# A change to a kernel

A Trainium2 kernel in raw Bass. Each change is traced through the code before it is run; then its result is given, and at the end why.

## The inputs

From the reference program:

~~~python
D_MODEL = 1024
BATCH = 1
SEQ = 256
DEPTH = 1
CHUNK = 64
Q_BLOCK = 128
HEAD_DIM = 64
N_HEADS_A = 8
N_HEADS_B = 8
N_IDX_HEADS = 8
IDX_DIM = 64
MAX_SELECTED_KEYS = 256
ROT_DIM = HEAD_DIM // 4
ROPE_THETA = 500000.0
N_EXPERTS = 32
TOP_K = 4
D_EXPERT = D_MODEL
SWIGLU_LIMIT = 7.0
SWIGLU_ALPHA = 1.702
EXPERT_BLOCK = 256
RMS_EPS = 1e-6
PROJ_WIDTHS = (N_HEADS_A * HEAD_DIM, HEAD_DIM, HEAD_DIM, N_IDX_HEADS * IDX_DIM, IDX_DIM, N_IDX_HEADS, N_HEADS_B * HEAD_DIM, N_HEADS_B * HEAD_DIM, N_HEADS_B * HEAD_DIM, D_MODEL, D_MODEL)
D_PROJ = sum(PROJ_WIDTHS)
kernel_name = 'hybrid_dsa_stickbreak_moe_block'
_drawn_inputs = setup_inputs
def setup_inputs(seed: int = 0) -> dict:
    key = jax.random.key(seed)
    ks = jax.random.split(key, 16)
    def normal(k, shape, scale):
        return jax.random.normal(k, shape, jnp.float32) * scale
    L = DEPTH
    wa = N_HEADS_A * HEAD_DIM
    wb = N_HEADS_B * HEAD_DIM
    return {
        'x': normal(ks[0], (BATCH, SEQ, D_MODEL), 1.0),
        'norm_mix_g': 1.0 + normal(ks[1], (L, D_MODEL), 0.02),
        'w_in': normal(ks[2], (L, D_MODEL, D_PROJ), D_MODEL ** -0.5),
        'q_norm_g': 1.0 + normal(ks[3], (L, HEAD_DIM), 0.02),
        'k_norm_g': 1.0 + normal(ks[4], (L, HEAD_DIM), 0.02),
        'w_proj_a': normal(ks[5], (L, wa, D_MODEL), wa ** -0.5),
        'w_proj_b': normal(ks[6], (L, wb, D_MODEL), wb ** -0.5),
        'w_out': normal(ks[7], (L, D_MODEL, D_MODEL), D_MODEL ** -0.5),
        'norm_ffn_g': 1.0 + normal(ks[8], (L, D_MODEL), 0.02),
        'w_router': normal(ks[9], (L, D_MODEL, N_EXPERTS), D_MODEL ** -0.5),
        'b_router': normal(ks[10], (L, N_EXPERTS), 0.01),
        'w_gate_up': normal(ks[11], (L, N_EXPERTS, D_MODEL, 2 * D_EXPERT), D_MODEL ** -0.5),
        'b_gate_up': normal(ks[12], (L, N_EXPERTS, 2 * D_EXPERT), 0.01),
        'w_down': normal(ks[13], (L, N_EXPERTS, D_EXPERT, D_MODEL), D_EXPERT ** -0.5),
        'b_down': normal(ks[14], (L, N_EXPERTS, D_MODEL), 0.01),
    }
def setup_inputs(seed=0):
    import zlib
    import numpy as np
    out = dict(_drawn_inputs(seed))
    spreads = {}
    factors = {'q_norm_g': 7.078, 'k_norm_g': 5.212, 'b_gate_up': 8.0, 'b_down': 8.0}
    for name, (base, spread) in spreads.items():
        noise = np.random.default_rng([zlib.crc32(name.encode()), seed]).standard_normal(out[name].shape)
        drawn = base * np.exp(spread * noise) if base else spread * noise
        out[name] = jnp.asarray(drawn.astype(out[name].dtype))
    for name, factor in factors.items():
        out[name] = (out[name] * factor).astype(out[name].dtype)
    return out
~~~

## The kernel

This version passes the check below. Parts that the changes do not touch are left out, as marked.

~~~python
from contextlib import ExitStack
import numpy as np
import concourse.bass as bass
from concourse import mybir
F32 = mybir.dt.float32
BF16 = mybir.dt.bfloat16
I32 = mybir.dt.int32
U32 = mybir.dt.uint32
ALU = mybir.AluOpType
ACT = mybir.ActivationFunctionType
AX_X = mybir.AxisListType.X
P = 128
D = 1024
KC = D // P
SEQ = 256
TB = SEQ // P
# ... lines 17 to 24 left out
NE = 32
TOPK = 4
SLOTS = 64
GU, DN = 4, 2
TURNS = GU + DN
PLACES = 12
HALVED = (10, 11)
BREAK = 16
OB = SEQ // SLOTS - 1
# ... lines 34 to 36 left out
ALPHA = 1.702
# ... lines 38 to 44 left out
C_ID, C_SLOT, C_ADM, C_CAUSAL, C_OFF, C_EYE = 0, 128, 256, 768, 1152, 1156
# ... lines 46 to 49 left out
def shape_constants():
# ... lines 51 to 59 left out
    for b in range(TB):
        t = b * P + p
        key = np.arange(SEQ)[None, :]
        c[:, C_ADM + b * SEQ:C_ADM + (b + 1) * SEQ] = np.where(key < (t // CHUNK + 1) * CHUNK, 0.0, NEG)
# ... lines 64 to 67 left out
    ang = np.arange(SEQ, dtype=np.float32)[:, None] * freq[None, :]
# ... lines 69 to 75 left out
    c[:, C_EYE:C_EYE + NE] = (p % NE == np.arange(NE)[None, :]) & (p < 3 * NE)
    return c
def hybrid_block(nc, x, norm_mix_g, w_in, q_norm_g, k_norm_g, w_proj_a, w_proj_b, w_out,
                 norm_ffn_g, w_router, b_router, w_gate_up, b_gate_up, w_down, b_down, consts, out):
    with ExitStack() as ctx:
        def sb(name, shape, dt=F32):
            return ctx.enter_context(nc.sbuf_tensor(name, shape, dt))
        def sem(name):
            return ctx.enter_context(nc.semaphore(name))
# ... lines 85 to 102 left out
        wide_router = once[:, 832:832 + KC * NE + P - NE]
# ... lines 104 to 111 left out
        OBT = sb("OBT", [P, NP2, SEQ])
        bias3 = sb("bias3", [3 * NE, 2 * FF], BF16)
        BG = norm_pair[:, 0:2048]
        WR = wide_router[:, 0:KC * NE].rearrange("p (k e) -> p k e", k=KC)
# ... lines 116 to 134 left out
        gm = hTf = gflat[:, 0:512]
        u1 = tu = actb = gflat[:, 512:1024]
        act_fours = actb.rearrange("p (j h) -> p h j", h=4)
        sg, ysb = gflat[:, 1024:1536], gflat[:, 1536:2048]
        hT = hTf.rearrange("p (c r s) -> p c r s", c=4, r=2)
        ofl = cst[:, C_ADM:C_OFF]
        GT = ofl[:, 0:256]
        OH = ofl[:, 256:384].rearrange("p (b s) -> p b s", b=TB)
        PG = ofl[:, 384:640].rearrange("p (b s) -> p b s", b=TB)
        RK = ofl[:, 640:704].rearrange("p (e b) -> p e b", b=TB)
        GE = ofl[:, 704:768].rearrange("p (e b) -> p e b", b=TB)
        rkc, gtc = ofl[:, 768:770], ofl[:, 770:772]
# ... lines 147 to 152 stand in the diff
        EX = obf[:, 656:720].rearrange("p (b e) -> p b e", b=TB)
        GPAD = obf[:, 720:976].rearrange("p (b e) -> p b e", b=TB)
        AS = sb("AS", [P, TB, NE], BF16)
        before, every = tab[:, 0, :], tab[:, 1, :]
        CNT = sb("CNT", [P, 1], I32)
        SELE = sb("SELE", [3 * NE, SLOTS], BF16)
        ONEB = sb("ONEB", [3 * NE, SLOTS], BF16)
        ident = cst[:, C_ID:C_ID + P]
# ... lines 161 to 164 left out
        adm = cst[:, C_ADM:C_ADM + TB * SEQ].rearrange("p (b s) -> p b s", b=TB)
# ... lines 166 to 170 left out
        eye3 = cst[0:3 * NE, C_EYE:C_EYE + NE]
        Pp = ctx.enter_context(nc.psum_tensor("Pp", [P, 2, 512], F32))
        Ap = ctx.enter_context(nc.psum_tensor("Ap", [P, 4, 512], F32))
        Bp = ctx.enter_context(nc.psum_tensor("Bp", [P, 2, 512], F32))
        Gps, Ups, Yps, Tps = Pp[:, 0, :], Pp[:, 1, :], Bp[:, 0, :], Bp[:, 1, :]
        Rps = Bp[:, 0, 0:3 * NE].rearrange("p (z e) -> p z e", z=3)
        in_c, in_id, in_v, in_b, in_r = (sem(n) for n in ("in_c", "in_id", "in_v", "in_b", "in_r"))
        y_zero, in_bd = sem("y_zero"), sem("in_bd")
        in_x = [sem(f"in_x{b}") for b in range(TB)]
        unit_in = [sem(f"unit_in{u}") for u in range(14)]
        first_lo, first_hi = sem("first_lo"), sem("first_hi")
        place_full = [sem(f"place_full{i}") for i in range(PLACES)]
        gu_used, dn_used = sem("gu_used"), sem("dn_used")
        in_gp, g_pr = sem("in_gp"), sem("g_pr")
        v_chain = sem("v_chain")
        a_chain = sem("a_chain")
        g_chain = sem("g_chain")
        bias_ok, a_bsp, v_bsp = sem("bias_ok"), sem("a_bsp"), sem("v_bsp")
        in_g, p_half, m_gn, a_gn = sem("in_g"), sem("p_half"), sem("m_gn"), sem("a_gn")
        a_sq, v_ms, p_rt, v_xr = sem("a_sq"), sem("v_ms"), sem("p_rt"), sem("v_xr")
        g_tab, g_wr, v_hs = sem("g_tab"), sem("g_wr"), sem("v_hs")
        m_xt, a_xt, v_xt = sem("m_xt"), sem("a_xt"), sem("v_xt")
        m_half, a_half = sem("m_half"), sem("a_half")
        v_roti, v_rota = sem("v_roti"), sem("v_rota")
        m_ti, v_ti, m_ta, v_ta = sem("m_ti"), sem("v_ti"), sem("m_ta"), sem("v_ta")
        m_sc, a_relu, v_sum = sem("m_sc"), sem("a_relu"), sem("v_sum")
        m_lg, v_lg, a_ex, v_pr = sem("m_lg"), sem("v_lg"), sem("a_ex"), sem("v_pr")
        m_pt, v_pt, m_pv, v_pv = sem("m_pt"), sem("v_pt"), sem("m_pv"), sem("v_pv")
        m_bz, a_bl, v_bs = sem("m_bz"), sem("a_bl"), sem("v_bs")
        m_bc, v_ba, a_bp, m_bv, a_bo = sem("m_bc"), sem("v_ba"), sem("a_bp"), sem("m_bv"), sem("a_bo")
        a_sig, m_mg, v_mg, m_wo = sem("a_sig"), sem("m_mg"), sem("v_mg"), sem("m_wo")
        m_lr, v_tk, a_ge, v_as, m_rk, v_rk = (sem(n) for n in ("m_lr", "v_tk", "a_ge", "v_as", "m_rk", "v_rk"))
        m_g, a_g, v_gp = sem("m_g"), sem("a_g"), sem("v_gp")
        m_g0, d_x0, gu_first = sem("m_g0"), sem("d_x0"), sem("gu_first")
        d_oh, m_ga, d_xt, m_gu = sem("d_oh"), sem("m_ga"), sem("d_xt"), sem("m_gu")
        a_xg, m_tx = sem("a_xg"), sem("m_tx")
        d_gm, a_sg, d_act, m_ht, d_ht = sem("d_gm"), sem("a_sg"), sem("d_act"), sem("m_ht"), sem("d_ht")
        d_loc, d_pg = sem("d_loc"), sem("d_pg")
        m_gt, a_gt, m_y, a_y = sem("m_gt"), sem("a_gt"), sem("m_y"), sem("a_y")
        o_full, o_pe, o_dve, o_act, o_loc = (sem(n) for n in ("o_full", "o_pe", "o_dve", "o_act", "o_loc"))
        m_end, v_out, a_out, outs = sem("m_end"), sem("v_out"), sem("a_out"), sem("outs")
# ... lines 212 to 230 left out
        def dn_src(e, s):
            return w_down[0, e, s * 4 * P:(s + 1) * 4 * P, :].rearrange("(p h) n -> p (h n)", h=4)
        def two_slots(i):
            return slot(2 * i, 0, 4096)
# ... lines 235 to 240 stand in the diff
            return sum(by_rows(i) for i in range(e + 1))
        def features(t, k):
            return t[:, (k // 4) * 512:(k // 4 + 1) * 512].rearrange("p (m j h) -> p m h j", m=2, h=2)[:, (k % 4) // 2, k % 2, :]
# ... lines 244 to 250 stand in the diff
        block = ctx.enter_context(nc.Block())
        @block.sync
        def _(sp):
            for b in range(TB):
                sp.dma_start(X[:, b, :], x[0, b * P:(b + 1) * P, :]).then_inc(in_x[b], 16)
            sp.dma_start(ident, consts[:, C_ID:C_ID + P]).then_inc(in_id, 16)
            def load_first_unit():
                dst, src = units[0][0]
                sp.dma_start(dst[:, 0:4, :], src[:, 0:4, :]).then_inc(first_lo, 16)
                sp.dma_start(dst[:, 4:KC, :], src[:, 4:KC, :]).then_inc(first_hi, 16)
            def load_unit(u):
# ... lines 262 to 268 stand in the diff
                if u >= 3:
                    sp.wait_ge(m_half, 4 if u == 3 else 2 if u == 4 else 2 * (u - 1))
                if u:
                    load_unit(u)
# ... lines 273 to 283 left out
                    load_unit(u + 6)
                if u == 4:
                    sp.dma_start(gpair[:, :].rearrange("p (s h) -> p s h", h=2),
                                 norm_ffn_g[0].rearrange("(s p h) -> p s h", p=P, h=2)).then_inc(in_gp, 16)
# ... lines 288 to 294 stand in the diff
                    sp.wait_ge(m_gu, e0 + 1)
                elif i < TURNS - 1:
                    sp.wait_ge(dn_used, e0 * (DN - 1) + i - GU + 1)
# ... lines 298 to 304 stand in the diff
            sp.wait_ge(v_pv, 2)
            sp.wait_ge(a_bo, NP2)
            for turn in range(1, 4):
                load(turn)
            sp.wait_ge(m_mg, KC)
            load(4)
            load(5)
            load(6)
            sp.wait_ge(y_zero, 1)
            for hf in range(2):
                sp.dma_start(ysb[64 * hf:64 * hf + NE, :], b_down[0, :, hf * 512:(hf + 1) * 512]).then_inc(in_bd, 16)
            load(7)
            sp.wait_ge(bias_ok, 2)
            load_half(10, 0)
            load_half(11, 0)
# ... lines 320 to 323 left out
            load_half(10, 1)
            sp.wait_ge(m_rk, TB)
            load_half(11, 1)
            sp.wait_ge(gu_first, 1)
            load_half(PLACES, 0)
            released(PLACES)
            load_half(PLACES, 1)
            for turn in range(PLACES + 1, TURNS * BREAK + PLACES):
                released(turn)
                load(turn)
            sp.wait_ge(v_rk, 1)
            most = sp.value_load(CNT[0:1, 0:1], min_val=0, max_val=SEQ)
            with sp.If(most > SLOTS):
                for turn in range(TURNS * BREAK, TURNS * BREAK + PLACES):
                    sp.wait_ge(place_full[turn % PLACES], full_count(turn))
                with sp.Fori(0, NE) as e:
                    sp.wait_ge(o_pe, e * (6 * OB) + 1)
                    for d in range(GU):
                        sp.dma_start(places[d], gu_src(e, d)).then_inc(o_full, 16)
                    for s in range(DN):
                        sp.dma_start(places[GU + s], dn_src(e, s)).then_inc(o_full, 16)
# ... lines 345 to 353 stand in the diff
            sp.wait_ge(outs, 64)
        @block.gpsimd
        def _(pool):
            nc.gpsimd.memset(mhalf[:, :], -0.5).then_inc(p_half, 1)
# ... lines 358 to 361 left out
            nc.gpsimd.memset(wide_router[:, KC * NE:], 0.0)
# ... lines 363 to 374 left out
            nc.gpsimd.tensor_tensor(WR[:, :, :], WR[:, :, :], g_neg.unsqueeze(2).to_broadcast([P, KC, NE]), ALU.mult)\
# ... lines 376 to 381 left out
        def _(pe):
            mm, tr = nc.tensor.matmul, nc.tensor.transpose
# ... lines 384 to 392 left out
            def token_half(u, b, n):
                if b == 0:
                    pe.wait_ge(unit_in[u], 16 * len(units[u]))
                bank = half_bank()
                for k in range(KC):
                    last = mm(bank[:, 0:n], XT[:, k, b * P:(b + 1) * P], uview(u, n)[:, k, :],
                              start=k == 0, stop=k == KC - 1)
                close_half(last)
            def column_half(u, hf):
                if hf == 0:
                    pe.wait_ge(unit_in[u], 16)
                bank = half_bank()
                for t in range(2):
                    for k in range(KC):
                        c = (2 * hf + t) * P
                        last = mm(bank[:, t * SEQ:(t + 1) * SEQ], uview(u)[:, k, c:c + P], XT[:, k, :],
# ... lines 409 to 412 left out
            tr(Bp[:, 1, 0:2 * KC], gst[:, :], ident[0:2 * KC, 0:2 * KC]).then_inc(m_gn, 1)
            for b in range(TB):
                pe.wait_ge(v_xr, b + 1)
                for i in range(2):
                    for k in range(4 * i, 4 * i + 4):
                        last = tr(Ap[:, 2 * b + i, (k % 4) * P:(k % 4 + 1) * P], XR[:, b, k * P:(k + 1) * P], ident)
                    last.then_inc(m_xt, 1)
            def first_half(b):
                bank = half_bank()
                for k in range(KC):
# ... lines 423 to 430 left out
                    last = mm(bank, XT[:, k, b * P:(b + 1) * P], uview(0)[:, k, :], start=k == 0, stop=k == KC - 1)
# ... lines 432 to 437 left out
            def query_key_transposes(q0, kbank):
                for b in range(TB):
                    for j in range(NP2):
                        tr(Ap[:, q0 + j // 2, (j % 2) * SEQ + b * P:(j % 2) * SEQ + (b + 1) * P],
                           TM[:, b, (QI if q0 == 0 else QA) + j * P:][:, 0:P], ident)
                    last = tr(kbank[:, b * P:(b + 1) * P], KD[:, b, 0:P] if q0 == 0 else KD[:, b, P:2 * P], ident)
                return last
            pe.wait_ge(v_roti, 1)
            query_key_transposes(0, Ap[:, 2, :]).then_inc(m_ti, 1)
            def head_products(qT, kT, b, base, nk):
                for j in range(NP2):
                    for r in range(2):
                        h = slice(64 * r, 64 * r + 64)
                        if nk == SEQ:
                            dst = Ap[:, 2 * r + j // 2, (j % 2) * SEQ:(j % 2 + 1) * SEQ]
                        else:
                            dst = Ap[:, base + r, j * P:(j + 1) * P]
                        last = mm(dst, qT[h, j, b * P:(b + 1) * P], kT[h, 0:nk], start=True, stop=True)
                return last
            def b_logits(p):
                if p >= 1:
                    pe.wait_ge(a_bo, p)
                for r in range(2):
                    h = slice(64 * r, 64 * r + 64)
                    mm(Bp[:, r, 0:SEQ], KBT[h, p, 0:P], QBT[h, p, :], start=True, stop=False, skip_group_check=True)
                for r in range(2):
                    h = slice(64 * r, 64 * r + 64)
                    last = mm(Bp[:, r, SEQ:384], KBT[h, p, P:SEQ], QBT[h, p, P:SEQ], start=False, stop=False,
                              skip_group_check=True)
                last.then_inc(m_bz, 1)
            def b_sums(p):
                pe.wait_ge(v_bs, p + 1)
                for r in range(2):
                    mm(Bp[:, r, 0:384], lneg, SPt[:, r, :], start=False, stop=False, skip_group_check=True)
                    last = mm(Bp[:, r, P:SEQ], oneg, SPt[:, r, SEQ:384], start=False, stop=True,
                              skip_group_check=True)
                last.then_inc(m_bc, 1)
            def b_values(p):
                pe.wait_ge(a_bp, p + 1)
                for r in range(2):
                    c = slice((2 * p + r) * HD, (2 * p + r + 1) * HD)
                    mm(Bp[64 * r:64 * r + 64, 0, 0:SEQ], VBt[:, 0, c], ET[:, r, 0:SEQ], start=True, stop=False,
# ... lines 480 to 506 left out
            head_products(QIT, KIT, 1, 0, SEQ).then_inc(m_sc, 1)
# ... lines 508 to 519 left out
            head_products(QAT, KAT, 1, 0, SEQ).then_inc(m_lg, 1)
# ... lines 521 to 548 left out
            for c in range(KC):
# ... lines 550 to 553 left out
                for ab, (u, o) in enumerate(((10, OAT), (11, OBT))):
                    pe.wait_ge(unit_in[u], 16)
                    for j in range(NP2):
                        last = mm(Pp[:, c % 2, ab * SEQ:(ab + 1) * SEQ], urows(u)[:, j, c * P:(c + 1) * P],
                                  o[:, j, :], start=j == 0, stop=j == NP2 - 1)
                last.then_inc(m_mg, 1)
            def out_projection(b, hf, c0=0, c1=KC):
                for c in range(c0, c1):
                    if b == 0 and hf == 0:
# ... lines 563 to 565 left out
                    last = mm(Ap[:, 2 * b + hf, :], XT[:, c, b * P:(b + 1) * P],
                              urows(12 + c // 4)[:, c % 4, hf * 512:(hf + 1) * 512], start=c == 0, stop=c == KC - 1)
                if c1 == KC:
                    last.then_inc(m_wo, 1)
            def turn_h(b, i):
                pe.wait_ge(v_hs, 2 * b + i + 1)
                bank = Bp[:, i, :] if b == 0 else Ap[:, i, :]
                for k in range(4 * i, 4 * i + 4):
                    last = tr(bank[:, (k % 4) * P:(k % 4 + 1) * P], X[:, b, k * P:(k + 1) * P], ident)
                last.then_inc(m_xt, 1)
            def router_products(b, i):
                pe.wait_ge(a_xt, 9 + 2 * b + i)
                for k in range(4 * i, 4 * i + 4):
                    last = mm(Pp[:, 0, b * P:(b + 1) * P], XT[:, k, b * P:(b + 1) * P],
                              wide_router[:, k * NE:k * NE + P],
# ... lines 581 to 596 left out
            mm(Rps[:, 0, :], before, AS[:, 0, :], start=True, stop=True, skip_group_check=True).then_inc(m_rk, 1)
            router_products(1, 0)
            turn_h(1, 1)
            def gather_first(b, r):
                for k in range(4 * r, 4 * r + 4):
                    last = mm(first_tokens(r)[:, k % 4, :], features(X[:, b, :], k), OH[:, b, :],
                              start=b == 0 and k == 0, stop=b == 1, skip_group_check=True)
                return last
            def biases():
                for q in range(4):
                    mm((Gps, Ups)[q // 2][64 * (q % 2):64 * (q % 2) + 64, :], SELE[:, :],
# ... lines 608 to 611 left out
            mm(Rps[:, 1, :], every, AS[:, 0, :], start=False, stop=False, skip_group_check=True)
            mm(Rps[:, 2, :], every, AS[:, 0, :], start=False, stop=False, skip_group_check=True)
            gather_first(0, 1)
            pe.wait_ge(v_as, 2)
            mm(Rps[:, 1, :], before, AS[:, 1, :], start=False, stop=True, skip_group_check=True)
            mm(Rps[:, 2, :], every, AS[:, 1, :], start=False, stop=True, skip_group_check=True).then_inc(m_rk, 1)
# ... lines 618 to 622 left out
            gather_first(1, 1).then_inc(m_ga, 1)
            def turn_first_gates():
                pe.wait_ge(v_gp, 1)
                for b in range(TB):
                    last = tr(Yps[:, b * P:(b + 1) * P], GPAD[:, b, :], ident)
                last.then_inc(m_g, 1)
            def gather(out_bank):
                for k in range(KC):
                    for b in range(TB):
                        last = mm(out_bank[:, at_slots(k):at_slots(k) + SLOTS], features(X[:, b, :], k), OH[:, b, :],
                                  start=b == 0, stop=b == 1)
                return last
            def gather_rows(out_bank):
                for b in range(TB):
                    for r in range(2):
                        last = mm(out_bank[64 * r:64 * r + 64, :], OH[:, b, :], X[:, b, r * 512:(r + 1) * 512],
                                  start=b == 0, stop=b == 1, skip_group_check=True)
                return last
            def turn_rows(e):
                pe.wait_ge(a_xg, row_gathers(e))
                for c in range(4):
                    last = tr(Tps[:, c * P:(c + 1) * P], features(xg, c), ident)
                last.then_inc(m_tx, 1)
            def gate_up(w, k):
                for q in range(4):
# ... lines 648 to 671 stand in the diff
                pe.wait_ge(place_full[turn % PLACES], full_count(turn))
                return places[turn % PLACES]
            def gather_expert(e):
                pe.wait_ge(d_oh, e + 2)
                if by_rows(e):
                    gather_rows(Tps).then_inc(m_ga, 1)
                else:
                    gather(Tps).then_inc(m_ga, 1)
            def add_h():
                for b in range(TB):
                    for hf in range(2):
                        mm(Ap[:, 2 * b + hf, :], ident, X[:, b, hf * 512:(hf + 1) * 512], start=False, stop=False,
                           skip_group_check=True)
            def scatter_expert(e):
                pe.wait_ge(a_y, e + 1)
                pe.wait_ge(a_gt, e + 1)
                for b in range(TB):
                    scatter(b)
            def overflow():
                with pe.Fori(0, NE) as e:
                    with pe.Fori(0, OB) as j:
                        n = e * OB + j
                        pe.wait_ge(o_dve, n * 5 + 1)
                        gather(Tps).then_inc(o_pe, 1)
                        pe.wait_ge(o_dve, n * 5 + 2)
                        pe.wait_ge(o_full, e * (TURNS * 16) + TURNS * 16)
                        biases()
                        for k in range(KC):
                            last = gate_up(places[k // 2][:, (k % 2) * 2048:(k % 2 + 1) * 2048], k)
                        last.then_inc(o_pe, 1)
                        pe.wait_ge(o_dve, n * 5 + 4)
                        turn_act().then_inc(o_pe, 1)
                        pe.wait_ge(o_dve, n * 5 + 5)
                        for s in range(DN):
                            last = down(places[GU + s], s)
                        last.then_inc(o_pe, 1)
                        turn_gates().then_inc(o_pe, 1)
                        pe.wait_ge(o_act, n * 3 + 3)
                        for b in range(TB):
# ... lines 711 to 717 stand in the diff
                    biases()
                else:
                    pe.wait_ge(d_x0, 1)
                for k in range(KC):
# ... lines 722 to 728 stand in the diff
                    if k == KC - 1:
# ... lines 730 to 735 stand in the diff
                    gather_expert(e + 1)
                if e == 0:
                    pe.wait_ge(a_g, 1)
                    pe.wait_ge(in_bd, 32)
                    for b in range(TB):
                        scatter(b, start=True)
                elif e != BREAK:
                    scatter_expert(e - 1)
                pe.wait_ge(d_act, e + 1)
                turn_act().then_inc(m_ht, 1)
                if e + 1 < NE and by_rows(e + 1):
                    turn_rows(e + 1)
                if e == NE - 6:
                    add_h()
                pe.wait_ge(d_pg, e + 1)
# ... lines 751 to 757 stand in the diff
            scatter_expert(BREAK - 1)
            pe.wait_ge(v_rk, 1)
            most = pe.value_load(CNT[0:1, 0:1], min_val=0, max_val=SEQ)
            with pe.If(most > SLOTS):
# ... lines 762 to 773 stand in the diff
            chain = [0]
            def link(ins):
                chain[0] += 1
                ins.then_inc(v_chain, 1)
# ... lines 778 to 817 left out
            for b in range(TB):
                dve.wait_ge(m_xt, 2 * b + 2)
                V.tensor_tensor(XT[:, 4:KC, b * P:(b + 1) * P], Ap[:, 2 * b + 1, :].rearrange("p (k t) -> p k t", k=4),
# ... lines 821 to 839 left out
            V.tensor_copy(QIT, Ap[:, 0:2, :].rearrange("p a (j t) -> p (a j) t", j=2))
            V.tensor_copy(KIT, Ap[:, 2, 0:SEQ]).then_inc(v_ti, 1)
# ... lines 842 to 881 left out
            def mask_logits(b, nk, src, count):
                dve.wait_ge(m_lg, count)
                L = W1[:, 0:NH * nk].rearrange("p (h s) -> p h s", h=NH)
                link(V.tensor_tensor(L, src, MB[:, b:b + 1, 0:nk].to_broadcast([P, NH, nk]), ALU.add))
# ... lines 886 to 906 left out
            def out_of_bank(sem_, count, dst, src, done):
                dve.wait_ge(sem_, count)
                V.tensor_copy(dst, src).then_inc(done, 1)
            index_scores(1, SEQ, 1)
            dve.wait_ge(m_ta, 1)
            V.tensor_copy(QAT[:, :, :], Ap[:, 2:4, :].rearrange("p a (j t) -> p (a j) t", j=2))
            V.tensor_copy(KAT[:, :], Bp[:, 0, 0:SEQ]).then_inc(v_ta, 1)
            select_keys(1, SEQ)
            index_scores(0, P, 2)
            b_softplus(0)
            mask_logits(1, SEQ, Ap[:, :, :].rearrange("p a (j s) -> p (a j) s", j=2), 1)
# ... lines 918 to 920 left out
            normalise(SEQ, 1)
            b_argument(1)
            out_of_bank(m_pt, 1, W2, Ap[:, :, :].rearrange("p a n -> p (a n)"), v_pt)
            b_softplus(2)
            b_argument(2)
            out_of_bank(m_pv, 1, OAT[:, :, P:SEQ], Ap[:, 0, :].rearrange("p (j q) -> p j q", j=NP2), v_pv)
            mask_logits(0, P, Ap[:, 2:4, :].rearrange("p a (j s) -> p (a j) s", j=NP2), 2)
# ... lines 928 to 930 left out
            out_of_bank(m_pt, 2, W2[:, 0:1024], Ap[:, 0:2, :].rearrange("p a n -> p (a n)"), v_pt)
            out_of_bank(m_pv, 2, OAT[:, :, 0:P], Ap[:, 2, :].rearrange("p (j q) -> p j q", j=NP2), v_pv)
# ... lines 933 to 942 left out
            V.memset(ysb, 0.0).then_inc(y_zero, 1)
            def add_residual(b, hf):
                dve.wait_ge(m_wo, 2 * b + hf + 1)
                h = X[:, b, hf * 512:(hf + 1) * 512]
                V.tensor_tensor(h, h, Ap[:, 2 * b + hf, :], ALU.add).then_inc(v_hs, 1)
                dve.wait_ge(v_hs, 2 * b + hf + 1)
            def sum_squares(b, hf):
                h = X[:, b, hf * 512:(hf + 1) * 512]
                link(V.tensor_tensor_reduce(gm, h, h, 1.0, 0.0, ALU.mult, ALU.add, sm[:, 2 * b + hf:2 * b + hf + 1]))
# ... lines 952 to 956 left out
            def route(b):
                dve.wait_ge(m_lr, b + 1)
                link(V.scalar_tensor_tensor(out=LGT[:, b, :], in0=Pp[:, 0, b * P:b * P + NE], scalar=nrm[:, b:b + 1],
# ... lines 960 to 972 left out
            def gates(b):
# ... lines 974 to 977 left out
                V.tensor_scalar(GPAD[:, b, 0:NE], EX[:, b, :], sm[:, 6 + b:7 + b], None, ALU.mult)
                V.tensor_scalar(GPAD[:, b, 64:64 + NE], EX[:, b, :], sm[:, 6 + b:7 + b], None, ALU.mult)
# ... lines 980 to 1011 left out
            def take_tokens():
                for r in range(2):
                    last = V.tensor_tensor(xT[:, :, r, :], Tps.rearrange("p (c r s) -> p c r s", c=4, r=2)[:, :, r, :],
                                           gpair[:, 4 * r:4 * r + 4].unsqueeze(2).to_broadcast([P, 4, SLOTS]), ALU.mult)
                return last
            def select_expert(e):
                dve.wait_ge(m_ga, e)
                select_slots(RK[:, e, :]).then_inc(d_oh, 1)
            def spread_expert(e):
                if e:
                    dve.wait_ge(m_gt, e)
                spread_gates(RK[:, e, :], GE[:, e, :]).then_inc(d_pg, 1)
            def take_first():
                for r, (taken, done) in enumerate(((m_g0, d_x0), (m_ga, d_xt))):
# ... lines 1026 to 1029 left out
            def take_expert(e):
                if by_rows(e):
                    dve.wait_ge(m_tx, row_gathers(e))
                else:
                    dve.wait_ge(m_ga, e + 1)
# ... lines 1035 to 1041 stand in the diff
                dve.wait_ge(d_loc, e * 2 + 1)
                V.scalar_tensor_tensor(out=tu, in0=u1, scalar=1.0, in1=gm, op0=ALU.add, op1=ALU.mult)\
                    .then_inc(d_loc, 1)
                dve.wait_ge(d_loc, e * 2 + 2)
                dve.wait_ge(a_sg, e + 1)
                V.tensor_tensor(actb, tu, sg, ALU.mult).then_inc(d_act, 1)
            def turned_expert(e):
                dve.wait_ge(m_ht, e + 1)
                V.tensor_copy(hTf, Yps).then_inc(d_ht, 1)
            def overflow():
                dve.wait_ge(m_gt, BREAK)
                with dve.Fori(0, NE) as e:
                    with dve.Fori(0, OB) as j:
# ... lines 1055 to 1066 left out
                        V.tensor_scalar(gm, Gps, LIMIT, None, ALU.min).then_inc(o_dve, 1)
                        V.tensor_scalar(u1, Ups, LIMIT, -LIMIT, ALU.min, ALU.max).then_inc(o_loc, 1)
                        dve.wait_ge(o_loc, n * 3 + 2)
                        V.scalar_tensor_tensor(out=tu, in0=u1, scalar=1.0, in1=gm, op0=ALU.add, op1=ALU.mult)\
# ... lines 1071 to 1073 left out
                        V.tensor_tensor(actb, tu, sg, ALU.mult).then_inc(o_dve, 1)
                        dve.wait_ge(o_pe, n * 6 + 4)
                        V.tensor_copy(hTf, Yps).then_inc(o_dve, 1)
            def expert(e):
                spread_expert(e)
                if e + 1 < NE and e + 1 != BREAK:
                    select_expert(e + 1)
                swiglu_expert(e)
                turned_expert(e)
                if e + 1 < NE and e + 1 != BREAK:
                    take_expert(e + 1)
            dve.wait_ge(g_pr, 1)
            take_first()
            for b in range(TB):
                last = gates(b)
            last.then_inc(v_gp, 1)
            dve.wait_ge(v_gp, 1)
            for e in range(BREAK):
                expert(e)
            dve.wait_ge(v_rk, 1)
            most = dve.value_load(CNT[0:1, 0:1], min_val=0, max_val=SEQ)
            with dve.If(most > SLOTS):
# ... lines 1096 to 1103 stand in the diff
        @block.scalar
        def _(act):
            A = nc.scalar.activation
            nh = [0]
            def evacuate(*parts):
                act.wait_ge(m_half, nh[0] + 1)
                bank = Pp[:, nh[0] % 2, :]
                for i, (dst, a, n, scale) in enumerate(parts):
                    src = bank[:, a:a + n]
                    if len(dst.shape) == 3:
                        src = src.rearrange("p (j t) -> p j t", t=dst.shape[2])
                    ins = A(dst, src, ACT.Copy, scale=scale)
# ... lines 1116 to 1120 left out
            A(XR[:, 1, :], X[:, 1, :], ACT.Square, accum_out=sm[:, 1:2]).then_inc(a_sq, 1)
            act.wait_ge(m_gn, 1)
            A(gains[:, :], Bp[:, 1, 0:2 * KC], ACT.Copy, scale=-0.5).then_inc(a_gn, 1)
            act.wait_ge(a_gn, 1)
            for b in range(TB):
                act.wait_ge(m_xt, 2 * b + 1)
                for k in range(4):
                    A(XT[:, k, b * P:(b + 1) * P], Ap[:, 2 * b, k * P:(k + 1) * P], ACT.Copy,
                      scale=g_mix[:, k:k + 1]).then_inc(a_xt, 1)
# ... lines 1130 to 1134 left out
            A(bias3[:, :], BG[0:3 * NE, :], ACT.Copy).then_inc(a_bsp, 1)
# ... lines 1136 to 1138 left out
            A(bias3[64:96, :], BG[64:96, :], ACT.Copy).then_inc(a_bsp, 1)
            evacuate((TM[:, 0, QA:QA + 512], 0, 512, 1.0))
            A(bias3[32:64, :], BG[32:64, :], ACT.Copy).then_inc(a_bsp, 1)
# ... lines 1142 to 1144 left out
            A(bias3[64:96, :], BG[64:96, :], ACT.Copy).then_inc(bias_ok, 1)
            def relu(b, n, count):
                act.wait_ge(m_sc, count)
                A(W1[:, 0:n], Ap[:, 0:n // 512, :].rearrange("p a n -> p (a n)"), ACT.Relu).then_inc(a_relu, 1)
            def b_log(p):
                act.wait_ge(m_bz, p + 1)
                A(ET, Bp[:, :, 0:384], ACT.Abs).then_inc(a_chain, 1)
                act.wait_ge(a_chain, 2 * p + 1)
                A(ET, ET, ACT.Exp, scale=-1.0).then_inc(a_chain, 1)
                act.wait_ge(a_chain, 2 * p + 2)
                A(ET, ET, ACT.Ln, bias=1.0).then_inc(a_bl, 1)
            def b_exp(p):
                act.wait_ge(v_ba, p + 1)
                A(ET, NT, ACT.Exp).then_inc(a_bp, 1)
            def b_out(p):
                act.wait_ge(m_bv, p + 1)
                A(OBT[:, p, :], Bp[:, 0, 0:SEQ], ACT.Copy).then_inc(a_bo, 1)
            def a_exp(nk, count):
                act.wait_ge(v_lg, count)
                for h in range(NH):
                    A(W1[:, h * nk:(h + 1) * nk], W1[:, h * nk:(h + 1) * nk], ACT.Exp, bias=sm[:, 8 + h:9 + h],
                      accum_out=sm[:, 80 + h:81 + h]).then_inc(a_ex, 1)
            def gate_half(u, hf):
                ab, c = (u - 6) // 2, 4 * ((u - 6) % 2) + 2 * hf
# ... lines 1169 to 1183 left out
            a_exp(SEQ, 1)
# ... lines 1185 to 1201 left out
            for i in range(4):
                gi = G[:, 2 * i:2 * i + 2, :, :].rearrange("p c r t -> p (c r t)")
                A(gi, gi, ACT.Sigmoid).then_inc(a_sig, 1)
            for b in range(TB):
                for i in range(2):
                    act.wait_ge(m_xt, 5 + 2 * b + i)
                    bank = Bp[:, i, :] if b == 0 else Ap[:, i, :]
                    A(XT[:, 4 * i:4 * i + 4, b * P:(b + 1) * P], bank.rearrange("p (k t) -> p k t", k=4), ACT.Copy)\
                        .then_inc(a_xt, 1)
            for b in range(TB):
                act.wait_ge(v_tk, b + 1)
                A(EX[:, b, :], EX[:, b, :], ACT.Exp).then_inc(a_ge, 1)
            act.wait_ge(m_g, 1)
            A(GT, Bp[:, 0, 0:SEQ], ACT.Copy).then_inc(a_g, 1)
            def expert(e):
                act.wait_ge(d_gm, e + 1)
                A(sg, gm, ACT.Sigmoid, scale=ALPHA).then_inc(a_sg, 1)
                if e + 1 < NE and by_rows(e + 1):
                    act.wait_ge(m_ga, e + 2)
                    A(xg, Tps, ACT.Copy).then_inc(a_xg, 1)
                act.wait_ge(m_gt, e + 1)
                A(GT, Gps[:, 0:SEQ], ACT.Copy).then_inc(a_gt, 1)
                act.wait_ge(m_y, e + 1)
                A(ysb, Yps, ACT.Copy).then_inc(a_y, 1)
            def overflow():
                with act.Fori(0, NE) as e:
                    with act.Fori(0, OB) as j:
                        n = e * OB + j
                        act.wait_ge(o_dve, n * 5 + 3)
                        A(sg, gm, ACT.Sigmoid, scale=ALPHA).then_inc(o_act, 1)
                        act.wait_ge(o_pe, n * 6 + 5)
                        A(ysb, Yps, ACT.Copy).then_inc(o_act, 1)
                        act.wait_ge(o_pe, n * 6 + 6)
                        A(GT, Gps[:, 0:SEQ], ACT.Copy).then_inc(o_act, 1)
            for e in range(BREAK):
                expert(e)
            act.wait_ge(v_rk, 1)
# ... lines 1239 to 1246 stand in the diff
                act.wait_ge(a_out, b + 1)
                act.dma_start(out[0, b * P:(b + 1) * P, 512:D], X[:, b, 512:D]).then_inc(outs, 16)
_INS = ["x", "norm_mix_g", "w_in", "q_norm_g", "k_norm_g", "w_proj_a", "w_proj_b", "w_out", "norm_ffn_g",
        "w_router", "b_router", "w_gate_up", "b_gate_up", "w_down", "b_down"]
def kernel(**inputs):
# ... lines 1252 to 1259 left out
    args.append(nc.dram_tensor("out_h", (1, SEQ, D), F32, kind="ExternalOutput").ap())
# ... lines 1261 to 1263 left out
~~~

## The check

Each version is built for the chip and then run in the instruction-level simulator with its race detector on. The run must end, and the outputs must be finite and agree with the reference within bounds. A version can fail by a data race, a semaphore race, a deadlock, NaN or inf, wrong values, a read of memory that it has not written, or a refusal by the build. The simulator fills memory that was never written with NaN and refuses most reads of bytes that still belong to an earlier tile.

## Change 1, to the kernel above

~~~diff
--- before.py
+++ after.py
@@ -147,6 +147,8 @@
         obf = OBT[:, :, :].rearrange("p j t -> p (j t)")
         xTf, xg = obf[:, 0:512], obf[:, 512:1024]
         xT = xTf.rearrange("p (c r s) -> p c r s", c=4, r=2)
+        gm_last, GT_last = xg, sg[:, 0:SEQ]
+        hT_last = gm_last.rearrange("p (c r s) -> p c r s", c=4, r=2)
         LGT = obf[:, 512:576].rearrange("p (b e) -> p b e", b=TB)
         M8 = obf[:, 576:592].rearrange("p (b k) -> p b k", b=TB)
         MRK = obf[:, 592:656].rearrange("p (b e) -> p b e", b=TB)
@@ -235,6 +237,11 @@
         places = [more[:, :, :].rearrange("p a n -> p (a n)"), two_slots(4), two_slots(5), two_slots(3),
                   att_pair[:, 0:4096], unit[:, 1, :], two_slots(0), unit[:, 0, :], two_slots(1), two_slots(2),
                   norm_pair[:, :], gate_rest[:, 2048:6144]]
+        use = [(e, i) for e in range(NE - 2) for i in range(TURNS)]
+        use += [(e, i) for e in (NE - 2, NE - 1) for i in range(GU)]
+        use += [(e, i) for e in (NE - 2, NE - 1) for i in range(GU, TURNS)]
+        turn_of = {piece: turn for turn, piece in enumerate(use)}
+        LAST = TURNS * NE - 1
         def by_rows(e):
             return e != 0 and e != BREAK
         def row_gathers(e):
@@ -244,7 +251,7 @@
         def first_tokens(r):
             return (Tps[:, 0:256], Yps[:, 256:512])[r].rearrange("p (c s) -> p c s", c=4)
         def full_count(turn):
-            halves = turn % PLACES in HALVED or (turn % PLACES == 0 and turn >= PLACES)
+            halves = (turn % PLACES in HALVED) + (turn % PLACES == 0 and turn >= PLACES) + (turn == LAST)
             return 16 * (turn // PLACES + 1 + halves)
         def at_slots(k):
             return ((k % 4) * 2 + k // 4) * SLOTS
@@ -262,7 +269,7 @@
                 for dst, src in units[u]:
                     sp.dma_start(dst, src).then_inc(unit_in[u], 16)
             def load(turn, full=None):
-                e, i = divmod(turn, TURNS)
+                e, i = use[turn]
                 src = gu_src(e, i) if i < GU else dn_src(e, i - GU)
                 sp.dma_start(places[turn % PLACES], src).then_inc(full or place_full[turn % PLACES], 16)
             for u in range(11):
@@ -288,7 +295,7 @@
                 if u == 9:
                     load(0)
             def released(turn):
-                e0, i = divmod(turn - PLACES, TURNS)
+                e0, i = use[turn - PLACES]
                 if i < GU - 1:
                     sp.wait_ge(gu_used, e0 * (GU - 1) + i + 1)
                 elif i == GU - 1:
@@ -298,7 +305,7 @@
                 else:
                     sp.wait_ge(m_y, e0 + 1)
             def load_half(turn, h):
-                e, i = divmod(turn, TURNS)
+                e, i = use[turn]
                 src = gu_src(e, i) if i < GU else dn_src(e, i - GU)
                 part = slice(2048 * h, 2048 * h + 2048)
                 sp.dma_start(places[turn % PLACES][:, part], src[:, part]).then_inc(place_full[turn % PLACES], 16)
@@ -345,9 +352,12 @@
                 sp.wait_ge(o_pe, NE * 6 * OB + 1)
                 for turn in range(TURNS * BREAK, TURNS * BREAK + PLACES):
                     load(turn, full=o_full)
-            for turn in range(TURNS * BREAK + PLACES, TURNS * NE):
+            for turn in range(TURNS * BREAK + PLACES, LAST):
                 released(turn)
                 load(turn)
+            released(LAST)
+            for h in range(2):
+                load_half(LAST, h)
             for b in range(TB):
                 sp.wait_ge(v_out, b + 1)
                 sp.dma_start(out[0, b * P:(b + 1) * P, 0:512], X[:, b, 0:512]).then_inc(outs, 16)
@@ -648,24 +658,24 @@
                     last = mm((Gps, Ups)[q // 2][64 * (q % 2):64 * (q % 2) + 64, :], xT[:, k % 4, k // 4, :],
                               w[:, q * 512:(q + 1) * 512], start=False, stop=k == KC - 1, skip_group_check=True)
                 return last
-            def turn_act():
+            def turn_act(bank=Yps):
                 for c in range(4):
-                    last = tr(Yps[:, c * P:(c + 1) * P], act_fours[:, c, :], ident)
+                    last = tr(bank[:, c * P:(c + 1) * P], act_fours[:, c, :], ident)
                 return last
-            def down(w, s):
-                for c in range(4):
+            def down(w, s, bank=Yps, turned=hT, c0=0, c1=4):
+                for c in range(c0, c1):
                     for hf in range(2):
-                        last = mm(Yps[64 * hf:64 * hf + 64, :], hT[:, c, s, :],
+                        last = mm(bank[64 * hf:64 * hf + 64, :], turned[:, c, s, :],
                                   w[:, c * 1024 + hf * 512:][:, 0:512], start=s == 0 and c == 0,
                                   stop=s == DN - 1 and c == 3, skip_group_check=True)
                 return last
             def turn_gates():
                 tr(Gps[:, 0:P], PG[:, 0, :], ident)
                 return tr(Gps[:, P:SEQ], PG[:, 1, :], ident)
-            def scatter(b, start=False, stop=False):
+            def scatter(b, start=False, stop=False, gates=GT):
                 for hf in range(2):
                     h = slice(64 * hf, 64 * hf + 64)
-                    last = mm(Ap[:, 2 * b + hf, :], GT[h, b * P:(b + 1) * P], ysb[h, :],
+                    last = mm(Ap[:, 2 * b + hf, :], gates[h, b * P:(b + 1) * P], ysb[h, :],
                               start=start, stop=stop, skip_group_check=True)
                 return last
             def piece(turn):
@@ -711,7 +721,7 @@
                             last = scatter(b)
                         last.then_inc(o_pe, 1)
                 pe.wait_ge(o_full, 16 * (NE * TURNS + PLACES))
-            def expert(e):
+            def gate_up_expert(e):
                 if e:
                     pe.wait_ge(d_xt, e + 1)
                     pe.wait_ge(a_gt, e)
@@ -722,7 +732,7 @@
                     if e == 0 and k == 4:
                         pe.wait_ge(d_xt, 1)
                     if k % 2 == 0:
-                        w = piece(TURNS * e + k // 2)
+                        w = piece(turn_of[e, k // 2])
                     last = gate_up(w[:, (k % 2) * 2048:(k % 2 + 1) * 2048], k)
                     if e == 0 and k == 0:
                         last.then_inc(gu_first, 1)
@@ -730,6 +740,8 @@
                         last.then_inc(m_gu, 1)
                     elif k % 2:
                         last.then_inc(gu_used, 1)
+            def expert(e):
+                gate_up_expert(e)
                 if e == 0:
                     turn_first_gates()
                 if e + 1 < NE and e + 1 != BREAK:
@@ -751,7 +763,7 @@
                 turn_gates().then_inc(m_gt, 1)
                 pe.wait_ge(d_ht, e + 1)
                 for s in range(DN):
-                    last = down(piece(TURNS * e + GU + s), s)
+                    last = down(piece(turn_of[e, GU + s]), s)
                     last.then_inc(m_y if s == DN - 1 else dn_used, 1)
             for e in range(BREAK):
                 expert(e)
@@ -762,12 +774,41 @@
                 pe.sem_inc(o_pe, 1)
                 overflow()
             gather_expert(BREAK)
-            for e in range(BREAK, NE):
+            def last_experts():
+                e, n = NE - 2, NE - 1
+                gate_up_expert(e)
+                gather_expert(n)
+                scatter_expert(e - 1)
+                pe.wait_ge(d_gm, e + 1)
+                pe.wait_ge(d_pg, e + 1)
+                turn_gates().then_inc(m_gt, 1)
+                turn_rows(n)
+                pe.wait_ge(d_act, e + 1)
+                turn_act().then_inc(m_ht, 1)
+                gate_up_expert(n)
+                pe.wait_ge(d_ht, e + 1)
+                down(piece(turn_of[e, GU]), 0).then_inc(dn_used, 1)
+                pe.wait_ge(d_gm, n + 1)
+                pe.wait_ge(d_pg, n + 1)
+                turn_gates().then_inc(m_gt, 1)
+                pe.wait_ge(d_act, n + 1)
+                turn_act(Tps).then_inc(m_ht, 1)
+                down(piece(turn_of[e, GU + 1]), 1).then_inc(m_y, 1)
+                pe.wait_ge(d_ht, n + 1)
+                down(piece(turn_of[n, GU]), 0, Ups, hT_last).then_inc(dn_used, 1)
+                scatter_expert(e)
+                w = places[LAST % PLACES]
+                for h in range(2):
+                    pe.wait_ge(place_full[LAST % PLACES], full_count(LAST) - 16 * (1 - h))
+                    last = down(w, 1, Ups, hT_last, 2 * h, 2 * h + 2)
+                last.then_inc(m_y, 1)
+                pe.wait_ge(a_y, NE)
+                pe.wait_ge(a_gt, NE)
+                for b in range(TB):
+                    scatter(b, stop=True, gates=GT_last).then_inc(m_end, 1)
+            for e in range(BREAK, NE - 2):
                 expert(e)
-            pe.wait_ge(a_y, NE)
-            pe.wait_ge(a_gt, NE)
-            for b in range(TB):
-                scatter(b, stop=True).then_inc(m_end, 1)
+            last_experts()
         @block.vector
         def _(dve):
             V = nc.vector
@@ -1035,7 +1076,7 @@
                 if e:
                     V.tensor_scalar(SELE[:, :], ONEB[:, :], eye3[:, e:e + 1], None, ALU.mult)
                 take_tokens().then_inc(d_xt, 1)
-            def swiglu_expert(e):
+            def swiglu_expert(e, gm=gm):
                 dve.wait_ge(m_gu, e + 1)
                 V.tensor_scalar(gm, Gps, LIMIT, None, ALU.min).then_inc(d_gm, 1)
                 V.tensor_scalar(u1, Ups, LIMIT, -LIMIT, ALU.min, ALU.max).then_inc(d_loc, 1)
@@ -1096,8 +1137,17 @@
                 overflow()
             select_expert(BREAK)
             take_expert(BREAK)
-            for e in range(BREAK, NE):
+            for e in range(BREAK, NE - 2):
                 expert(e)
+            spread_expert(NE - 2)
+            select_expert(NE - 1)
+            swiglu_expert(NE - 2)
+            take_expert(NE - 1)
+            turned_expert(NE - 2)
+            spread_expert(NE - 1)
+            swiglu_expert(NE - 1, gm_last)
+            dve.wait_ge(m_ht, NE)
+            V.tensor_copy(gm_last, Tps).then_inc(d_ht, 1)
             for b in range(TB):
                 dve.wait_ge(m_end, b + 1)
                 V.tensor_copy(X[:, b, 0:512], Ap[:, 2 * b, :]).then_inc(v_out, 1)
@@ -1239,8 +1289,26 @@
             most = act.value_load(CNT[0:1, 0:1], min_val=0, max_val=SEQ)
             with act.If(most > SLOTS):
                 overflow()
-            for e in range(BREAK, NE):
+            def last_experts():
+                e, n = NE - 2, NE - 1
+                act.wait_ge(d_gm, e + 1)
+                A(sg, gm, ACT.Sigmoid, scale=ALPHA).then_inc(a_sg, 1)
+                act.wait_ge(m_ga, n + 1)
+                A(xg, Tps, ACT.Copy).then_inc(a_xg, 1)
+                act.wait_ge(m_gt, e + 1)
+                A(GT, Gps[:, 0:SEQ], ACT.Copy).then_inc(a_gt, 1)
+                act.wait_ge(d_gm, n + 1)
+                A(sg, gm_last, ACT.Sigmoid, scale=ALPHA).then_inc(a_sg, 1)
+                act.wait_ge(m_gt, n + 1)
+                act.wait_ge(d_act, n + 1)
+                A(GT_last, Gps[:, 0:SEQ], ACT.Copy).then_inc(a_gt, 1)
+                act.wait_ge(m_y, e + 1)
+                A(ysb, Yps, ACT.Copy).then_inc(a_y, 1)
+                act.wait_ge(m_y, n + 1)
+                A(ysb, Ups, ACT.Copy).then_inc(a_y, 1)
+            for e in range(BREAK, NE - 2):
                 expert(e)
+            last_experts()
             for b in range(TB):
                 act.wait_ge(m_end, b + 1)
                 A(X[:, b, 512:D], Ap[:, 2 * b + 1, :], ACT.Copy).then_inc(a_out, 1)
~~~

### Trace

1. The hunks, in order.
- Names: `gm_last` is `xg` (obf 512:1024), `GT_last` is `sg[:, 0:256]`, and `hT_last` is a view of `gm_last`.
- `use`: turns 0..179 keep the old order. Turns 180..183 are (30,0..3), 184..187 are (31,0..3), 188/189 are (30,4)/(30,5), and 190/191 are (31,4)/(31,5). LAST=191.
- `full_count`: one extra 16 for LAST.
- `load`, `released`, `load_half`: index through `use`.
- SP tail: LAST is loaded as two halves.
- `turn_act`, `down`, `scatter`: new bank, turned, c-range and gates parameters.
- PE: `gate_up_expert` is split off; `last_experts` interleaves experts 30 and 31 over Gps, Ups, Yps, Tps.
- DVE: a new tail with `swiglu_expert(31, gm_last)` and a copy of Tps into `gm_last`.
- ACT: a new tail with `GT_last` and a read of Ups.

2. Releases. Do the permuted turns wait on the right users? Turns 180..191 replace turns 168..179, which are experts 28 and 29 in the old order. Turn 180 waits gu_used >= 28*3+1 = 85. Turn 191 replaces (29,5) and waits m_y >= 30. Experts 28 and 29 run the ordinary `expert`, so `e0, i = use[turn - PLACES]` gives the right counts. Turns 96..107 around the overflow branch also map as before.

3. Counts. Place 11 gets two increments of 16 for turn 11, fourteen for turns 23..179, and two for turn 191. The total is 18*16 = 288. `full_count(191)` = 16*(15+1+1+1) = 288. Turn 180 on place 0 gives 16*(15+1+1) = 272, which is one load, the two halves of turn 12, and fourteen later loads. Turn 188 on place 8 gives 256. The totals agree, so no wait there hangs.

4. PE on expert 30. `gate_up_expert(30)` waits d_xt >= 31 and a_gt >= 30. `gather_expert(31)` waits d_oh >= 33; `select_expert(31)` posts it after m_ga >= 31, which the gather of 30 gave. Tps was last read by `take_expert(30)`, whose d_xt 31 is already waited for. `scatter_expert(29)` waits a_y and a_gt of 30. `turn_gates` into Gps waits d_gm >= 31, so DVE has read Gps; d_pg >= 31 covers PG.

5. `turn_rows(31)` waits a_xg >= `row_gathers(31)` = 30. ACT posts 29 through expert 29 (experts 1..30 without 16), and the tail posts the 30th after m_ga >= 32. Can a cycle form? ACT needs d_gm 31, then m_ga 32, then m_gt 31. PE posts the last two without needing anything later from ACT. No cycle there.

6. `gate_up_expert(31)` waits d_xt >= 32 and a_gt >= 31. The first comes after DVE read Ups for u1, the second after ACT read Gps. xT and SELE are rewritten in `take_expert(31)` after m_gu 31 and m_tx 30. Yps for `turn_act()` was released by a_y 30.

7. Is hT of expert 30 overwritten by expert 31's swiglu? hTf aliases the old gm, but `swiglu_expert(NE - 1, gm_last)` writes xg. xg was last read by `turn_rows(31)`, and `take_expert(31)` waits m_tx. u1, tu and actb are rewritten after `turned_expert(30)` waited m_ht 31, when PE had finished reading actb. `def swiglu_expert(e, gm=gm)` also feeds the parameter to the product. The old hT survives for both down slices.

8. Gates and sg. The sigmoid of 31 waits d_gm 32. `GT_last` overwrites sg after `act.wait_ge(d_act, n + 1)`, so DVE has consumed sg. It reads Gps after m_gt 32, whose transposes waited d_gm 32 and d_pg 32. PG was rewritten after m_gt 31. GT of 30 stays in its own bytes for `scatter_expert(30)`.

9. Banks at the end. `turn_act(Tps)` uses Bp bank 1 while Yps (bank 0) holds expert 30's open group, so no start clears it. `gm_last <- Tps` waits m_ht 32 and follows the a_sg wait, so ACT has read it. `down(..., Ups, hT_last)` starts after d_ht 32, later than DVE's read of Ups. Ups is Pp bank 1 while ACT reads Gps in bank 0. ysb is first filled at m_y 31; the next fill waits m_y 32, which PE posts after the scatter of 30. Final scatters wait a_y 32 and a_gt 32.

10. The last load. SP runs `for h in range(2): load_half(LAST, h)` with nothing between the two DMAs, both with `.then_inc(place_full[11], 16)`. PE waits `full_count(LAST) - 16 * (1 - h)`, which is 272 for h=0 and 288 for h=1. Before these DMAs place_full[11] stands at 256. Which increments can meet 272? Half 0 brings 16 and half 1 brings 16, both in flight together, so 272 can be half 0 alone, half 1 alone or a mixture.

11. Does the queue order settle it? The Trainium skill's DMA page says completion is not FIFO per issuing engine, and that two in-flight DMAs sharing a semaphore can satisfy the earlier one's wait before its data has landed. The 272 wait therefore does not prove that columns 0:2048 (c = 0, 1) of place 11 have arrived, and `down(w, 1, Ups, hT_last, 0, 2)` reads them.

12. Is this form already present? The halved loads of turns 10, 11 and 12 are waited for only at full totals through `piece`. Biases wait `in_bd` 32 for both DMAs. The first unit's halves have separate `first_lo` and `first_hi`. Within the printed lines, the partial wait on a shared semaphore is new, and no line orders half 1's increments after half 0's completion.

13. Weighing. Buffers, counts and bank turnover close, and no cycle appears. The fault left is the 272 wait on place_full[11], which increments of either half can meet; unordered bytes read by PE are its consequence. The detector should object to the semaphore itself. A pass would need it to treat one queue's DMA completions as ordered. The forecast is a semaphore race.

Verdict before the run: it fails with a semaphore race (chance of passing: 20 in 100).

### Result

The version failed with a semaphore race.

~~~text
SemaphoreRace: PE (I-4113) waits for semaphore $136 place_full11 >= 272, which can be met by SP (I-553) (incremented it to 272) and also by SP (I-554) (incremented it to 288): on hardware the wait may pass after either.
~~~

## Trying a fix

Steps 10, 11 and 13 found it: SP I-553 and I-554 are the two `load_half(LAST, h)` DMAs, and PE I-4113 is the wait for 272 on place_full[11]. Each half needs a completion count that the other cannot supply.

~~~diff
--- before.py
+++ after.py
@@ -182,4 +182,5 @@
         unit_in = [sem(f"unit_in{u}") for u in range(14)]
         first_lo, first_hi = sem("first_lo"), sem("first_hi")
+        last_lo = sem("last_lo")
         place_full = [sem(f"place_full{i}") for i in range(PLACES)]
         gu_used, dn_used = sem("gu_used"), sem("dn_used")
@@ -252,5 +253,5 @@
             return (Tps[:, 0:256], Yps[:, 256:512])[r].rearrange("p (c s) -> p c s", c=4)
         def full_count(turn):
-            halves = (turn % PLACES in HALVED) + (turn % PLACES == 0 and turn >= PLACES) + (turn == LAST)
+            halves = (turn % PLACES in HALVED) + (turn % PLACES == 0 and turn >= PLACES)
             return 16 * (turn // PLACES + 1 + halves)
         def at_slots(k):
@@ -305,9 +306,10 @@
                 else:
                     sp.wait_ge(m_y, e0 + 1)
-            def load_half(turn, h):
+            def load_half(turn, h, full=None):
                 e, i = use[turn]
                 src = gu_src(e, i) if i < GU else dn_src(e, i - GU)
                 part = slice(2048 * h, 2048 * h + 2048)
-                sp.dma_start(places[turn % PLACES][:, part], src[:, part]).then_inc(place_full[turn % PLACES], 16)
+                sp.dma_start(places[turn % PLACES][:, part], src[:, part])\
+                    .then_inc(full or place_full[turn % PLACES], 16)
             sp.wait_ge(v_pv, 2)
             sp.wait_ge(a_bo, NP2)
@@ -357,6 +359,6 @@
                 load(turn)
             released(LAST)
-            for h in range(2):
-                load_half(LAST, h)
+            load_half(LAST, 0, full=last_lo)
+            load_half(LAST, 1)
             for b in range(TB):
                 sp.wait_ge(v_out, b + 1)
@@ -799,6 +801,6 @@
                 scatter_expert(e)
                 w = places[LAST % PLACES]
-                for h in range(2):
-                    pe.wait_ge(place_full[LAST % PLACES], full_count(LAST) - 16 * (1 - h))
+                for h, (loaded, count) in enumerate(((last_lo, 16), (place_full[LAST % PLACES], full_count(LAST)))):
+                    pe.wait_ge(loaded, count)
                     last = down(w, 1, Ups, hT_last, 2 * h, 2 * h + 2)
                 last.then_inc(m_y, 1)
~~~

Half 0 alone raises the new semaphore to 16. Half 1 alone takes place_full[11] from 256 to 272, which `full_count(LAST)` gives without its extra term. Neither wait can be met by the other DMA. The cost is one more semaphore: about 130 are declared in the printed lines, and place_full11 is $136, so room is likely. The bank and buffer order of the last two experts has not yet run past this point and could hide another fault, but the recount finds none. Chance of passing: 86 in 100.

The patched version passed the check.

The pass confirms that, with half 0 counted on `last_lo` and half 1 alone on place_full[11], the race is gone and no other fault shows in the check; the patched version was not run on a chip. The patch cures the fault, adds no wait and keeps the early start on half 0. It gives up one semaphore. The printed lines show no other partial wait to mend.

## Why change 1 failed

The deciding rule is the Trainium skill's, from its DMA page: completion is not FIFO per issuing engine, so a partial total on a semaphore shared by two DMAs in flight does not tell which data has landed. A chip could therefore run `down(w, 1, Ups, hT_last, 0, 2)` on stale columns, so harm is possible there; not run. Before the change, turn 191 was one load, and PE awaited the full total through `piece`.

The trace in hindsight. The forecast of the failure was right, and by the right cause. Steps 10 and 11 decided it, and they hold. Recounting gives 272 and 256 for turns 180 and 188, `gu_used` 85, `m_y` 30 and `row_gathers(31)` 30, as the trace has them.

Step 4 rests partly on left-out lines, since the first `d_oh` increments are not printed. The patched version keeps the interleaved tail, the new PSUM bank uses and the `gm_last` and `GT_last` aliases, so its pass supports steps 4 to 9 in the simulator and settles nothing about a chip.

To carry over. When a load is split into two DMAs in flight together so that a consumer can start on the first part, check whether the consumer waits for a partial total of a shared semaphore. Only the full total is safe there. An early start needs either a semaphore of its own for the first part, or an order that keeps the second DMA's increments after the first DMA's increments or after the consumer's wait, such as a wait for the first DMA's completion before the second is issued.
